# A change to a kernel

A Trainium2 kernel in raw Bass. Each change is traced through the code before it is run; then its result is given, and at the end why.

## The inputs

From the reference program:

~~~python
D_MODEL = 1024
BATCH = 1
SEQ = 256
DEPTH = 2
MLA_HEADS = 4
QK_NOPE_DIM = 128
QK_ROPE_DIM = 64
QK_HEAD_DIM = QK_NOPE_DIM + QK_ROPE_DIM
V_HEAD_DIM = 128
Q_LORA_RANK = 256
KV_LORA_RANK = 128
ROPE_THETA = 10000.0
SB_HEADS = 4
SB_HEAD_DIM = 128
D_FF = 2816
CONV_WIDTH = 3
BLOCK_Q = 128
SUB = 16
N_SUB = BLOCK_Q // SUB
EPS = 1e-6
N_MOD = 6
MLA_WIDTH = MLA_HEADS * V_HEAD_DIM
SB_WIDTH = SB_HEADS * SB_HEAD_DIM
IN_SPLITS = (Q_LORA_RANK, KV_LORA_RANK, QK_ROPE_DIM, SB_WIDTH, SB_WIDTH, SB_WIDTH, D_MODEL, D_MODEL)
D_IN = sum(IN_SPLITS)
IN_SPLIT_POINTS = [sum(IN_SPLITS[:i + 1]) for i in range(len(IN_SPLITS) - 1)]
GRID_W = 64
CTX_LEN = 256
HEAD_DIM = 64
N_HEADS_A = 8
N_KV_A = 2
N_HEADS_B = 8
N_KV_B = 2
BRANCH_WIDTH = 512
CONV_K = 3
WINDOW = 128
Q_BLOCK = 128
N_BRANCH = 3
N_EXPERTS = 16
EXPERT_HIDDEN = 1024
CAPACITY_FACTOR = 2
ROPE_BASE = 10000.0
NEG_INF = -1e30
KV_A = N_KV_A * HEAD_DIM
KV_B = N_KV_B * HEAD_DIM
KV_END = 2 * KV_A + 2 * KV_B
def setup_inputs(seed=0):
    out = dict(first_inputs(seed))
    for name, value in second_inputs(seed + 1).items():
        if name != "x":
            out[name + "_2"] = value
    return out
def setup_inputs(seed=0):
    import zlib
    import numpy as np
    out = dict(_drawn_inputs(seed))
    spreads = {}
    factors = {'g_norm1': 7.918,
     'b_in': 6.365,
     'g_q_lat': 8.0,
     'g_kv_lat': 8.0,
     'g_q_head': 8.0,
     'g_k_head': 8.0,
     'g_norm2': 5.15,
     'b_conv': 5.183,
     'ctx_2': 2.939,
     'g_mix_2': 5.053,
     'g_ffn_2': 17.013,
     'qg_a_2': 38.721,
     'kg_a_2': 37.868,
     'qg_b_2': 50.464,
     'kg_b_2': 58.255,
     'sink_b_2': 8.0}
    for name, (base, spread) in spreads.items():
        noise = np.random.default_rng([zlib.crc32(name.encode()), seed]).standard_normal(out[name].shape)
        drawn = base * np.exp(spread * noise) if base else spread * noise
        out[name] = __import__('jax').numpy.asarray(drawn.astype(out[name].dtype))
    for name, factor in factors.items():
        out[name] = (out[name] * factor).astype(out[name].dtype)
    return out
~~~

## The kernel

This version passes the check below. Parts that the changes do not touch are left out, as marked.

~~~python
from contextlib import ExitStack
import numpy as np
import concourse.bass as bass
from concourse import mybir
F32 = mybir.dt.float32
I32 = mybir.dt.int32
U32 = mybir.dt.uint32
ALU = mybir.AluOpType
ACT = mybir.ActivationFunctionType
AX = mybir.AxisListType.X
P = 128
T = 256
D = 1024
KT = D // P
SLOTS = 6
CH = 4096
EPS = 1e-6
FF = 2816
FT = FF // P
# ... lines 20 to 31 left out
def each(name, n):
    return [(name, i) for i in range(n)]
def shares(phase, site, t=0):
    def part(name, i, js, streams):
        return [(name, 4 * i + j, s) for j in js for s in streams]
    def run(name, tiles, streams):
# ... lines 38 to 44 stand in the diff
        if site == "second":
            return part("own", 7, range(4), (0,))
        if site == "heads":
            return part("own", 8 + t, range(4), (0,))
        c = t // 2
        if site == "up" and c < 2:
            return part("own", 10 + c, half, (0,))
        if site == "up" and c < 10:
            return part("next", c // 2 - 1, (2 * (c % 2) + t % 2,), (0,) if phase == "b0" else (0, 1))
        return []
    both = (0, 1) if phase == "d0" else (0,)
    if site == "a":
        return run("own", (16 + t,), both)
    if phase == "d0":
        if site == "b":
            return run("own", (24 + t,), both)
        if site == "c":
            return run("own", (36 + t,), both)
        return (run("own", range(33, 36), both) if t == 0 else []) + run("next", range(4 * t, 4 * t + 4), both)
    if site == "b":
        return run("own", range(24 + 2 * t, 26 + 2 * t) if t < 6 else (), both)
    if site == "c":
        return run("own", range(36 + 2 * t, 38 + 2 * t) if t < 6 else (), both)
    return []
# ... lines 69 to 123 left out
    return [("htok", 2 * tok) for tok in range(2 if layer else 4)]
def last_turns(layer):
    return [("htok", 2 * tok + 1) for tok in range(2 if layer else 4)]
def plan(phase):
# ... lines 128 to 134 stand in the diff
        out += each("br", 4) + [x for t in range(4, KT) for x in (("gates", t), ("br", t))]
        out += each("out", KT) + [("ss2", 0), ("up", 0), ("upv", 0)] + each("up", FT)[1:]
        out += [("ssx", 0)] * (phase == "b1") + each("down", KT)
    elif phase in ("d0", "d1"):
        layer = int(phase[1])
        out = [("ss1", 0)] + [("ssx", 0)] * layer + dense_jobs(layer) + branch_jobs("b", phase)
# ... lines 141 to 144 left out
    else:
# ... lines 146 to 149 left out
        for e in range(1, GROUP):
            out += [("eg", e), ("eu", e)]
            out += [("cols", 0)] + each("bc", 1 if phase[1] == "1" else 2) if g == 0 and e == 1 else []
            out += [("eh", e - 1), ("ey", e - 1)]
        out += [("eh", GROUP - 1), ("ey", GROUP - 1)] + (each("xs", KT) if g < GROUPS - 1 else [])
        out += each("scat", 2 * KT if phase == "e03" else KT)
        return each("pad", -len(out) % 8) + out
# ... lines 157 to 169 stand in the diff
    if phase[0] == "d":
        nexts = each("next", 4) if phase == "d0" else []
        return [("kv", 0), ("qa", 0), ("qb", 0), ("gatea", 0), ("own", 4), ("wa", 0), ("own", 5), ("gatea", 1), ("gateb", 0),
                ("own", 6), ("wb", 0), ("own", 7), ("gateb", 1), ("own", 8), ("conv", 0), ("conv", 1)] + nexts[:1] + \
            [("conv", 2)] + nexts[1:] + [("gatec", 0), ("wc", 0), ("own", 9), ("own", 10), ("gatec", 1), ("own", 11),
# ... lines 175 to 183 left out
NUMBER = {ph: {x: j for j, x in enumerate(PLANS[ph])} for ph in PHASES}
CONST = {}
ROUND = 12582912.0
TWO_PI = (6.28125, 0.0019350051879882812, 3.019916e-07)
PER = {
# ... lines 189 to 195 stand in the diff
    "b1": {
        "raw_ready": 8, "sq_ready": 18, "norm_log": 3, "root_ready": 6, "h_ready": 24, "act_step": 11,
        "log_ready": 1, "sb_ready": 4, "probs_ready": 8, "conv_ready": 22, "gate_ready": 22, "first_gate": 1,
        "gain_ready": 1, "up_ready": 1, "sum_ready": 2, "h_scaled": 24, "dve_step": 93, "softplus_ready": 1,
# ... lines 200 to 236 left out
NC_FIRST = CONST["window"][0]
NC_BOTH = CONST["rowhalf"][0]
NC_SECOND = NC_BOTH + NC_COLS - NC_FIRST
NC_ROOM = NC_FIRST + 1536
# ... lines 241 to 251 left out
class Book:
    def __init__(self, nc, ctx, per):
        self.nc, self.ctx, self.per = nc, ctx, per
        self.signals, self.engine, self.loop, self.seen, self.totals = [], None, None, {}, {}
    def semaphore(self, name):
        s = Signal(self, name)
        self.signals.append(s)
        return s
# ... lines 260 to 277 left out
class Signal:
    def __init__(self, book, name):
        self.book, self.name = book, name
        self.sem = book.ctx.enter_context(book.nc.semaphore(name))
        self.base = self.taken = self.made = self.all = 0
    def inc(self):
        self.made += 1
        self.all += 1
        return self.sem, 1
    def take(self, n=1):
        self.taken += n
        return self.sem, self.base + self.taken
    def skip(self, n=1):
        self.taken += n
class Rings:
    def __init__(self, nc, ctx):
        self.banks = [ctx.enter_context(nc.psum_tensor(f"bank{b}", [P, 512], F32)) for b in range(8)]
        self.full_sem = [ctx.enter_context(nc.semaphore(f"bank{b}_full")) for b in range(8)]
        self.free_sem = [ctx.enter_context(nc.semaphore(f"bank{b}_free")) for b in range(8)]
        self.slot_full = [ctx.enter_context(nc.semaphore(f"slot{s}_full")) for s in range(SLOTS)]
        self.slot_used = [ctx.enter_context(nc.semaphore(f"slot{s}_used")) for s in range(SLOTS)]
    def phase(self, name):
        self.name = name
        self.job0 = self.chunk0 = 0
        for ph in PHASES[:PHASES.index(name)]:
            self.job0 += len(PLANS[ph]) // 8
            self.chunk0 += CHUNKS[ph]
# ... lines 305 to 307 left out
    def bank(self, job, i=0):
        return self.banks[NUMBER[self.name][job, i] % 8]
    def full(self, job, i=0):
        b, n = self.use(job, i)
        return self.full_sem[b], n
    def free(self, job, i=0):
        b, n = self.use(job, i)
        return self.free_sem[b], n
    def filled(self, job, i=0):
        return self.full_sem[NUMBER[self.name][job, i] % 8], 1
# ... lines 318 to 323 stand in the diff
    def evac(self, job, i=0):
        b, n = self.use(job, i)
        return self.free_sem[b], n + 1
def two_stacks(nc, weights, held, const, par1, par2, c_rows, x_cols, positions, out, per):
    ctx = ExitStack()
    with ctx:
        def sb(name, shape, dt=F32):
            return ctx.enter_context(nc.sbuf_tensor(name, shape, dt))
        book = Book(nc, ctx, per)
        R = Rings(nc, ctx)
        ring = sb("ring", [P, SLOTS, CH])
        cst = sb("cst", [P, NC_ROOM])
# ... lines 336 to 338 left out
        mod_next = sb("mod_next", [P, 48, 2])
        mod = sb("mod", [P, 48, 2])
        gains = sb("gains", [P, KT, 2])
        small = sb("small", [P, 48])
        one1 = sb("one1", [1, P])
        X = sb("X", [P, KT, 2 * T])
# ... lines 345 to 353 left out
        ident, ones, block64 = const_of("ident"), const_of("ones"), const_of("block64")
# ... lines 355 to 367 left out
        def q1(L, name, j=0, w=1):
            at, _ = PAR1[name]
            return pars1[:, L, at + j:at + j + w]
# ... lines 371 to 373 left out
        def area(at, *shape):
            n = int(np.prod(shape))
            assert at + n <= WORK, (at, shape)
            a = work[:, at:at + n]
            if len(shape) == 2:
                a = a.rearrange("p (a b) -> p a b", a=shape[0])
            if len(shape) == 3:
                a = a.rearrange("p (a b c) -> p a b c", a=shape[0], b=shape[1])
            return a
        qf, kf = area(0, 6, T), area(1536, 6, T)
        sq = area(3072, 11, T)
        ms, rs = area(5888, 6, T), area(7424, 6, T)
        sp = area(8960, H1, 384)
        zm = area(10496, H1, 384)
        qsb, ksb = area(12032, H1, T), area(13056, H1, T)
        vmla = area(14080, 2, 512)
        krw, lat = h[:, 0, T:2 * T], h[:, 1:4, T:2 * T]
        latsq = h[:, 4:7, T:2 * T]
        vsb = X[:, 0:4, T:2 * T]
# ... lines 393 to 395 left out
        merged1 = area(8960, KT, T)
        sig1, tmp1 = area(11008, 2, 512), area(12032, 2, 512)
        hid = area(0, FT, T)
        conv1, sg1 = area(5632, 3, 512), area(7168, 2, T)
# ... lines 400 to 406 stand in the diff
        vt2 = area(2048, 4, 256)
        qf2, qb2 = area(3072, 4, 512), area(5120, 4, 512)
        y2 = {"a": qf2, "b": qb2, "c": area(0, 4, 512)}
        y2_first = {**y2, "c": area(3072, 4, 512)}
# ... lines 411 to 465 left out
        def blocks_of(places):
# ... lines 467 to 472 left out
            assert len(out) == CH // 512
            return out
        def weight_mix(n):
            at = (11264, 12800, 11264, 5120, 11264, 5120, 11264)[n]
# ... lines 477 to 494 stand in the diff
        held_in = [ctx.enter_context(nc.semaphore(f"held{n}_in")) for n in range(len(HELD_ALL))]
        vrow = room[:, 512:1536].rearrange("p (a b) -> p a b", a=2)
        posi = area(1280, T).bitcast(I32)
        csig = area(12032, 6, 512)
        craw = area(8960, 3 * D)[0:1]
        ang = area(0, 5, T)
        block = ctx.enter_context(nc.Block())
        @block.sync
# ... lines 503 to 519 stand in the diff
                        sp_.wait_ge(R.slot_used[s], i)
                        sp_.dma_start(ring[:, s, :], weights[bass.ds(i * SLOTS + s, 1)].rearrange("a p c -> (a p) c"))\
                           .then_inc(R.slot_full[s], 16)
            def single(c, arrived):
                s = c % SLOTS
                sp_.wait_ge(R.slot_used[s], c // SLOTS)
                if arrived is None:
                    sp_.dma_start(ring[:, s, :], weights[c]).then_inc(R.slot_full[s], 16)
                    return
                for j in range(4):
                    cols = slice(j * D, (j + 1) * D)
                    sp_.dma_start(ring[:, s, cols], weights[c, :, cols]).then_inc(arrived[j] if j < 3 else R.slot_full[s], 16)
# ... lines 532 to 541 left out
            for a, b in ((0, 4), (4, 7), (7, 8)):
                sp_.wait_ge(*R.evac("scat", b - 1))
                sp_.dma_start(out[:, a:b], X[:, a:b, 0:T]).then_inc(out_done, 16)
            sp_.wait_ge(out_done, 48)
        @block.gpsimd
        def _(pool):
# ... lines 548 to 551 left out
            pool.wait_ge(*R.evac("lat", 3))
# ... lines 553 to 556 left out
            pool.dma_start(X[:, :, T:2 * T], x_cols[:, 1]).then_inc(second_in, 16)
            pool.dma_start(cst[:, NC_BOTH:NC_SECOND], const[:, NC_FIRST:NC_COLS]).then_inc(second_in, 16)
# ... lines 559 to 598 left out
        def _(pe):
            book.start("PE")
            used = []
            def mm(o, l, r, start, stop, signal=None, turn=False):
                ins = nc.tensor.matmul(o, l, r, start=start, stop=stop, is_transpose=True) if turn else \
                    nc.tensor.matmul(o, l, r, start=start, stop=stop)
                if signal is not None:
                    ins.then_inc(*signal)
                elif used:
                    ins.then_inc(R.slot_used[used.pop(0) % SLOTS], 1)
            def product(job, i, groups):
                pe.wait_ge(*R.free(job, i))
                last = len(groups) - 1
                for g, (cols, terms) in enumerate(groups):
                    for n, (l, r) in enumerate(terms):
                        end = n == len(terms) - 1
                        mm(cols, l, r, n == 0, end, R.filled(job, i) if end and g == last else None)
            def turned(job, i, pieces):
                pe.wait_ge(*R.free(job, i))
# ... lines 618 to 621 left out
            def tile_of(c, k, j, w=512):
                return ring[:, c % SLOTS, k * w + j * P:k * w + (j + 1) * P]
            def sumsq(job, nt, each=1):
                pe.wait_ge(*R.free(job))
                bank = R.bank(job)
                for k in range(KT):
                    if k % each == 0:
                        pe.wait_ge(*tile_squared.take())
# ... lines 630 to 633 left out
            def from_h(job, i, c, j, nt, streams=0):
                pe.wait_ge(*R.free(job, i))
                bank = R.bank(job, i)
                for k in range(KT):
                    if streams:
                        pe.wait_ge(*h_ready.take(streams))
                    mm(bank[:, 0:nt], tile_of(c, k, j), h[:, k, 0:nt], k == 0, k == KT - 1,
                       R.filled(job, i) if k == KT - 1 else None)
            def from_raw(job, i, c, j, ready=None):
                pe.wait_ge(*R.free(job, i))
                for k in range(KT):
                    if ready:
# ... lines 646 to 669 stand in the diff
                        pe.wait_ge(*R.evac("lat", 3))
                        product("sslat", 0, [(bank[:, 0:T], [(ones, latsq[:, 0]), (ones, latsq[:, 1])]),
                                             (bank[:, T:512], [(ones, latsq[:, 2])])])
                for i in range(H1):
                    if i == 0:
                        pe.wait_ge(*R.evac("ksb", 3))
                    product("z", i, [(R.bank("z", i)[:, 0:T], [(ksb[:, i, 0:P], qsb[:, i, :])]),
                                     (R.bank("z", i)[:, T:384], [(ksb[:, i, P:T], qsb[:, i, P:T])])])
                pe.wait_ge(*R.loaded(low))
# ... lines 679 to 689 left out
                def head_squares(job, s0, rope):
                    for m in range(2):
                        pe.wait_ge(*R.free(job, m))
# ... lines 693 to 703 left out
                pe.wait_ge(*R.loaded(vs))
# ... lines 705 to 708 left out
                pe.wait_ge(*softplus_ready.take())
                for i in range(H1):
                    bank = R.bank("cum", i)
                    pe.wait_ge(*R.free("cum", i))
# ... lines 713 to 718 left out
                def both_gates(t):
                    cm, cs = R.chunk("gm", t // 4), R.chunk("gs", t // 4)
                    if t % 4 == 0:
                        pe.wait_ge(*R.loaded(cm))
                        pe.wait_ge(*R.loaded(cs))
# ... lines 724 to 729 left out
                for i in range(H1):
                    pe.wait_ge(*sb_ready.take())
                    bank = R.bank("sb_v", i)
                    if i == 0:
                        pe.wait_ge(*R.evac("vsb", 1))
                    pe.wait_ge(*R.free("sb_v", i))
# ... lines 736 to 738 left out
                def two_scores(i0):
                    for i in range(i0, i0 + 4):
                        hd, qt = divmod(i, 2)
                        n = (qt + 1) * P
                        pe.wait_ge(*R.free("s", i))
# ... lines 744 to 771 left out
                wm, ws = R.chunk("wm"), R.chunk("ws")
# ... lines 773 to 849 left out
            def dense(layer):
# ... lines 851 to 974 left out
                for s in range(nt // T):
                    rows = slice(32 * s, 32 * s + 16)
# ... lines 977 to 1010 left out
            def gate_pair(b, t):
# ... lines 1012 to 1019 left out
                first = n == 0
# ... lines 1021 to 1058 left out
            def experts(layer, g):
# ... lines 1060 to 1150 left out
                if last and layer == 0:
# ... lines 1152 to 1154 left out
                    def squares_of(s, tiles):
                        R.phase("d1")
                        job = ("ss1", "ssx")[s]
                        for t in tiles:
                            if t == 0:
                                pe.wait_ge(*R.free(job))
                            pe.wait_ge(*tile_squared.take())
# ... lines 1162 to 1182 left out
            pe.wait_ge(*one_ready.take())
# ... lines 1184 to 1200 left out
        def _(act):
# ... lines 1202 to 1209 left out
            def settle(ins):
                ins.then_inc(*act_step.inc())
                act.wait_ge(*act_step.take())
            def squares(job, nt, signal, tiles=range(KT)):
                for t in tiles:
                    act.wait_ge(*R.evac(job, t))
                    A(h[:, t, 0:nt], X[:, t, 0:nt], ACT.Square).then_inc(*signal.inc())
            def squares_few(layer, nt, tiles):
                room = few[layer].shape[1]
                for t in tiles:
                    act.wait_ge(*R.evac("out", t))
                    if t == room or t > room + 1:
                        act.wait_ge(*square_added.take())
                    A(few[layer][:, t % room, 0:nt], X[:, t, 0:nt], ACT.Square).then_inc(*sq_ready.inc())
            def squares_raw(job, tile0, signal, ready):
                for t in range(KT):
                    act.wait_ge(*R.evac(job, t))
                    A(h[:, t, 0:T], X[:, t, 0:T], ACT.Square).then_inc(*signal.inc())
                    if t == 0:
                        act.wait_ge(*gain_ready.take())
                        A(raw[:, :, T:T + 1], mod[:, tile0:tile0 + KT, 0:1], ACT.Copy)
                    A(raw[:, t, 0:T], X[:, t, 0:T], ACT.Identity, scale=gains[:, t, 0:1]).then_inc(*ready.inc())
            def norm_root(job, r, t):
                act.wait_ge(*R.full(job))
                A(r, R.bank(job)[:, 0:r.shape[1]], ACT.Ln, bias=const_of("eps"), scale=1.0 / D).then_inc(*norm_log.inc())
                act.wait_ge(*norm_log.take())
                settle(A(r, r, ACT.Exp, scale=-0.5))
                A(t, r, ACT.Square).then_inc(*root_ready.inc())
            def root(m, r, t):
                settle(A(r, m, ACT.Ln))
                settle(A(r, r, ACT.Exp, scale=-0.5))
                A(t, r, ACT.Square).then_inc(*root_ready.inc())
            def shifts(tile0, streams):
                for k in range(KT):
                    for s in streams:
                        act.wait_ge(*h_scaled.take())
# ... lines 1246 to 1259 stand in the diff
                    A(latsq[:, j] if j < 3 else sq[:, 10], bank, ACT.Square, bias=q1(L, "b_lat", j)).then_inc(*R.freed("lat", j))
                for job, to in (("qsb", qsb), ("ksb", ksb)):
                    for j in range(4):
                        act.wait_ge(*R.full(job, j))
                        A(to[:, j], R.bank(job, j)[:, 0:T], ACT.Identity, bias=q1(L, "b_" + job, j)).then_inc(*R.freed(job, j))
                    if job == "qsb":
                        act.wait_ge(*R.evac("sslat"))
                        root(ms[:, 0:2], rs[:, 0:2], sq[:, 0:2])
                if L == 0:
                    for n in range(2):
                        act.wait_ge(*angle_ready.take())
                        A(trig[:, n], ang[:, 1 + n], ACT.Sin).then_inc(*angles_done.inc())
# ... lines 1272 to 1275 left out
                A(sp[:, :, :], sp[:, :, :], ACT.Ln, bias=1.0).then_inc(*log_ready.inc())
                for j in range(10):
# ... lines 1278 to 1281 left out
                    A(sq[:, s], bank, ACT.Square).then_inc(*R.freed(job, i))
# ... lines 1283 to 1288 left out
                def both_gates(t):
# ... lines 1290 to 1294 left out
                    A(sig1[:, t % 2, T:512], bank[:, T:512], func, bias=q1(L, "b_gs", t)).then_inc(*R.freed("gates", t))
                act.wait_ge(*sb_ready.take(H1))
                both_gates(0)
                for i in range(H1):
                    act.wait_ge(*R.full("sb_v", i))
                    A(ysb[:, i], R.bank("sb_v", i)[:, 0:T], ACT.Copy).then_inc(*R.freed("sb_v", i))
                for job, i in mla_heads():
                    if job == "gates":
                        if i == 1:
                            both_gates(i)
                        elif i == 2:
# ... lines 1306 to 1308 left out
                            A(sig1[:, :, :], sig1[:, :, :], ACT.Sigmoid).then_inc(*first_gate.inc())
                    elif job == "s":
                        n, u = (i % 2 + 1) * P, i % 4
                        act.wait_ge(*top_ready.take())
                        A(sc1[:, u, 0:n], sc1[:, u, 0:n], ACT.Exp, bias=small[:, 4 + u:5 + u],
                          accum_out=small[:, 8 + u:9 + u]).then_inc(*probs_ready.inc())
                    elif job == "turn":
                        act.wait_ge(*R.full("turn", i))
                        A(pt1[:, i % 2], R.bank("turn", i)[:, 0:384], ACT.Copy).then_inc(*R.freed("turn", i))
                    else:
                        act.wait_ge(*R.full("mla_v", i))
                        A(ymla[:, i], R.bank("mla_v", i)[:, 0:T], ACT.Copy).then_inc(*R.freed("mla_v", i))
# ... lines 1321 to 1327 left out
                for p in range(FT + 1):
                    if p < FT:
                        act.wait_ge(*(R.full("up", p) if p else up_ready.take()))
# ... lines 1331 to 1333 left out
                        for half in range(2):
                            i = half * FT + p
                            ins = A(cv[:, half * T:(half + 1) * T], up_of(p, half), ACT.Identity,
                                    scale=q1(L, "cw", 2 * 2 * FT + i), bias=q1(L, "cb", i))
# ... lines 1338 to 1527 left out
        def _(dve):
            book.start("DVE")
            TS, TT, STT = nc.vector.tensor_scalar, nc.vector.tensor_tensor, nc.vector.scalar_tensor_tensor
            def settle(ins):
                ins.then_inc(*dve_step.inc())
                dve.wait_ge(*dve_step.take())
            def wide(a, n=2):
                return a.unsqueeze(1).to_broadcast([P, n, a.shape[1]])
            def modulate(jobs, junk, front=None):
                for n, (name, t, s) in enumerate(jobs):
                    c = R.chunk(name, t // 4)
                    if n == 0 and front is not None:
                        dve.wait_ge(front, 16)
                    elif n == 0 or jobs[n - 1][1] // 4 != t // 4:
                        dve.wait_ge(*R.loaded(c))
                    row = crow[:, 0] if R.name in ("a0", "b0") or R.name == "b1" and name == "own" else crow[:, 1 + s]
                    to = mod_next if name == "next" else mod
                    tile = ring[:, c % SLOTS, (t % 4) * D:(t % 4 + 1) * D]
                    first = n + 1 < len(jobs) and jobs[n + 1][1] == t
                    ins = STT(junk[:, :] if first else tile, tile, 1.0, row, ALU.mult, ALU.mult, accum_out=to[:, t, s:s + 1])
                    if first:
                        ins.then_inc(*product_done.inc())
                    elif n and jobs[n - 1][1] == t:
                        dve.wait_ge(*product_done.take())
                    if (n == len(jobs) - 1 or jobs[n + 1][1] // 4 != t // 4) and t % 4 == 3:
                        ins.then_inc(R.slot_used[c % SLOTS], 1)
            def biased(b_ada, t0, n):
                settle(TT(mod[:, t0:t0 + n], mod[:, t0:t0 + n], b_ada[:, t0:t0 + n].unsqueeze(2).to_broadcast([P, n, 2]), ALU.add))
            def modulation(b_ada, g, signal=dve_step):
                settle(TT(mod[:, 0:16], mod_next[:, 0:16], b_ada[:, 0:16].unsqueeze(2).to_broadcast([P, 16, 2]), ALU.add))
                gain(g, 8, signal)
            def gain(g, tile0, signal=dve_step):
                settle_to(STT(gains[:, :, :], mod[:, tile0:tile0 + 8], 1.0, g.unsqueeze(2).to_broadcast([P, KT, 2]), ALU.add, ALU.mult), signal)
# ... lines 1561 to 1592 left out
            def add_square(k, nt, ready):
                if k >= 0:
                    dve.wait_ge(*sq_ready.take())
                if k >= 1:
                    dense = R.name[0] == "d"
                    own = few[int(R.name[1])] if dense else h
# ... lines 1599 to 1615 left out
            def first_stack(L):
                if L:
                    norm("ss1", ms[:, 0], rs[:, 0], sq[:, 0], (0,))
                    for j in range(2):
                        dve.wait_ge(*R.full("lat", j))
                        TT(shifted[:, j:j + 1], R.bank("lat", j)[:, T:T + 1], q1(L, "b_lat", j), ALU.add)
                        TT(lat[:, j], R.bank("lat", j)[:, 0:T], rs[:, 0], ALU.mult).then_inc(*R.freed("lat", j))
# ... lines 1623 to 1625 left out
                dve.wait_ge(*R.full("sslat"))
                mean(ms[:, 0], R.bank("sslat")[:, 0:T], 256, "sslat")
                mean(ms[:, 1], R.bank("sslat")[:, T:512], 128, "sslat").then_inc(*R.freed("sslat"))
                dve.wait_ge(*R.evac("sslat"))
# ... lines 1630 to 1633 left out
                for i in range(H1):
                    dve.wait_ge(*R.full("z", i))
                    STT(zm[:, i], R.bank("z", i)[:, 0:384], SC_SB, const_of("past"), ALU.mult, ALU.add).then_inc(*R.freed("z", i))
                dve.wait_ge(*R.evac("z", H1 - 1))
                if L == 0:
                    dve.wait_ge(*angles_done.take(2))
                    settle(TS(trig[:, 1], trig[:, 1], const_of("sign"), None, ALU.mult))
                modulate(shares(R.name, "second"), spent)
                dve.wait_ge(*log_ready.take())
                STT(sp[:, :, :], zm[:, :, :], 0.0, sp[:, :, :], ALU.max, ALU.add).then_inc(*softplus_ready.inc())
# ... lines 1644 to 1661 left out
                for i in range(2):
                    dve.wait_ge(*R.full("vsb", i))
                    TT(X[:, 2 * i:2 * i + 2, T:2 * T], R.bank("vsb", i)[:, :].rearrange("p (a b) -> p a b", a=2),
                       vrow[:, L].rearrange("p (a b) -> p a b", a=2), ALU.add).then_inc(*R.freed("vsb", i))
# ... lines 1666 to 1678 left out
                def scores(i):
# ... lines 1680 to 1682 left out
                    STT(sc1[:, u, 0:n], R.bank("s", i)[:, 0:n], SC_MLA, mask, ALU.mult, ALU.add).then_inc(*R.freed("s", i))
                    dve.wait_ge(*R.evac("s", i))
                    settle(nc.vector.tensor_reduce(small[:, u:u + 1], sc1[:, u, 0:n], AX, ALU.max))
                    TS(small[:, 4 + u:5 + u], small[:, u:u + 1], -1.0, None, ALU.mult).then_inc(*top_ready.inc())
                def normed(i):
# ... lines 1688 to 1690 left out
                    TS(sc1[:, u, 0:n], sc1[:, u, 0:n], small[:, 12 + u:13 + u], None, ALU.mult).then_inc(*probs_normed.inc())
# ... lines 1692 to 1698 left out
                for t in range(KT):
                    dve.wait_ge(*R.full("br", t))
                    if t == 0:
                        dve.wait_ge(*first_gate.take())
                    elif t >= 2:
                        dve.wait_ge(*R.evac("gates", t))
# ... lines 1705 to 1710 stand in the diff
                norm("ss2", ms[:, 0], rs[:, 0], ms[:, 2], (0,))
                firsts = [R.bank(job) for job in ("up", "upv")]
                for n, job in enumerate(("up", "upv")):
                    dve.wait_ge(*R.full(job))
                    nc.vector.tensor_copy(shifted[:, n:n + 1], firsts[n][:, T:T + 1])
# ... lines 1716 to 1748 left out
                if L:
                    dve.wait_ge(second_in, 48)
                    modulation(q2(0, "b_ada", 0, 48), q2(0, "g1", 0, 8))
                    dve.wait_ge(*sq_ready.take(2))
# ... lines 1753 to 1765 left out
            def dense(layer):
# ... lines 1767 to 1883 left out
                rows = 32 * (nt // T) - 16
# ... lines 1885 to 1949 left out
            def settle_to(ins, signal):
                ins.then_inc(*signal.inc())
                dve.wait_ge(*signal.take())
# ... lines 1953 to 1972 left out
            def mix_weights(n):
# ... lines 1974 to 1981 left out
                TT(s4, a12, s2, ALU.subtract).then_inc(*weights_mixed.inc())
            def gate_pair(n, share, nt):
# ... lines 1984 to 1986 left out
                dve.wait_ge(*base_kept.take())
# ... lines 1988 to 1999 left out
                dve.wait_ge(*gates_open.take())
# ... lines 2001 to 2057 left out
            nc.vector.memset(one1[:, :], 1.0).then_inc(*one_ready.inc())
            nc.vector.memset(mod_next[:, :, :], 0.0)
            settle(nc.vector.memset(mod[:, :, :], 0.0))
            R.phase("a0")
            def rows(js):
                for j in js:
                    dve.wait_ge(*c_ready.take())
# ... lines 2065 to 2070 stand in the diff
                modulate(jobs[2:], spent)
            rows((0, 1))
# ... lines 2073 to 2079 stand in the diff
            for L in range(2):
# ... lines 2081 to 2097 stand in the diff
                R.phase(f"d{layer}")
                dense(layer)
                for g in range(GROUPS):
                    R.phase(PASSES[layer][g])
                    experts(layer, g)
# ... lines 2103 to 2114 left out
def chunks_of(i, stack, l):
    out = {}
    def put(name, a):
        out.update({(name, n): c for n, c in enumerate(a)})
    if stack == 1:
        w = i["w_in"][l]
        put("lat", chunked(np.concatenate([w[:, 0:448], w[:, 384:448]], 1), 512))
        for name, a in (("qsb", 448), ("ksb", 960), ("vsb", 1472)):
            put(name, chunked(w[:, a:a + 512], 512))
        uq = i["w_uq"][l].reshape(256, 4, 192)
        uq = np.concatenate([uq[:, :, :128].reshape(256, 512), uq[:, :, 128:].reshape(256, 256)], 1)
        ukv = i["w_ukv"][l].reshape(128, 4, 2, 128).transpose(0, 2, 1, 3).reshape(128, 1024)
        put("low", padded(np.concatenate([chunked(uq, 768), chunked(ukv, 1024)], 2)))
        put("gm", chunked(w[:, 1984:3008], 512))
        put("gs", chunked(w[:, 3008:4032], 512))
        put("wm", chunked(i["w_branch_mla"][l], 1024))
        put("ws", chunked(i["w_branch_sb"][l], 1024))
        put("out", chunked(i["w_out"][l], 512))
        put("up", chunked(i["w_up"][l].reshape(D, 2, 11, 256).transpose(0, 2, 1, 3).reshape(D, 2 * FF), 512))
        put("down", np.concatenate([padded(chunked(i["w_down"][l][a:a + 1024, half:half + 512], 512))
                                    for half in (0, 512) for a in range(0, FF, 1024)]))
        return out
    w, wb = i["w_in_2"][l], i["w_branch_2"][l]
    put("kv", chunked(w[:, 0:512], 512))
    put("qa", chunked(w[:, 512:1024], 512))
    put("qb", chunked(w[:, 1024:1536], 512))
    put("conv", chunked(w[:, 1536:3072].reshape(D, 3, 4, 128)[:, [1, 2, 0]].transpose(0, 2, 1, 3).reshape(D, 1536), 512))
    for n, b in enumerate("abc"):
        put("gate" + b, chunked(w[:, 3072 + n * 1024:3072 + (n + 1) * 1024], 512))
        put("w" + b, chunked(wb[n], 1024))
    put("out", chunked(i["w_out_2"][l], 512))
    return out
def stream(i):
    ada = [np.asarray(a).T.reshape(12, 4, P, D).transpose(0, 2, 1, 3).reshape(12, P, CH) for a in (*i["w_ada"], *i["w_ada_2"])]
    out, kept = [ada[0][0:4]], []
    for phase, l, stack in (("b0", 0, 1), ("b1", 1, 1), ("d0", 0, 2), ("e00", 0, 0), ("d1", 1, 2), ("e10", 1, 0)):
        if stack:
            named = chunks_of(i, stack, l)
            here = 2 * (stack - 1) + l
            named.update({("own", n): c for n, c in enumerate(ada[here])})
            named.update({("next", n): c for n, c in enumerate(ada[here + 1])} if here < 3 else {})
            out.append(np.stack([named[x] for x in CHUNK_PLANS[phase]]))
# ... lines 2157 to 2165 left out
def params(i):
    f = feature_cols
    b = i["b_in"]
    lat = np.concatenate([b[:, 0:448], b[:, 384:448]], 1)
    heads = lambda g: np.concatenate([f(g[:, :128]), f(np.concatenate([g[:, 128:], g[:, 128:]], 1))], -1)
# ... lines 2171 to 2180 left out
def kernel(**inputs):
# ... lines 2182 to 2185 left out
    streamed, kept = stream(i)
# ... lines 2187 to 2200 left out
~~~

## The check

Each version is built for the chip and then run in the instruction-level simulator with its race detector on. The run must end, and the outputs must be finite and agree with the reference within bounds. A version can fail by a data race, a semaphore race, a deadlock, NaN or inf, wrong values, a read of memory that it has not written, or a refusal by the build. The simulator fills memory that was never written with NaN and refuses most reads of bytes that still belong to an earlier tile.

## Change 1, to the kernel above

~~~diff
--- before.py
+++ after.py
@@ -38,7 +38,10 @@
         return [(name, j, s) for j in tiles for s in streams]
     half = (0, 1) if t % 2 == 0 else (2, 3)
     if phase == "a0":
-        return [x for i in range(4) for x in part("next", i, range(4), (0,))]
+        return [x for i in (2, 3, 0, 1) for x in part("next", i, range(4), (0,))]
+    if phase == "b0" and site in ("first", "second", "heads", "branches"):
+        chunks = {"first": (4, 5), "second": (6,), "heads": (7 + t,), "branches": (9,) if t == 3 else ()}[site]
+        return [x for i in chunks for x in part("own", i, range(4), (0,))]
     if phase[0] == "b":
         if site == "first":
             return [x for i in range(4, 7) for x in part("own", i, range(4), (0,))]
@@ -128,7 +131,9 @@
     if phase == "a0":
         return each("row", 6) + each("pad", 2)
     if phase[0] == "b":
-        out = [("ss1", 0)] + each("lat", 4) + each("qsb", 4) + [("sslat", 0)] + each("ksb", 4) + each("z", 4)
+        out = [("ss1", 0)] + each("lat", 4)
+        out += [("shrow", 0), ("qsb", 0), ("shcol", 0)] + each("qsb", 4)[1:] if phase == "b0" else each("qsb", 4)
+        out += [("sslat", 0)] + each("ksb", 4) + each("z", 4)
         out += each("q", 6) + each("k", 4) + each("vmla", 2) + each("ssq", 2) + each("ssk", 2) + each("vsb", 2)
         out += each("cum", 4) + [("swap", 0), ("swap", 1), ("gates", 0)] + each("sb_v", 4)
         out += mla_heads()
@@ -157,13 +162,18 @@
     return out + each("pad", -len(out) % 8)
 HELD = {"e00": [("gu", 3), ("gu", 6), ("gu", 7)], "e10": [("gu", 3), ("gu", 6), ("gu", 7), ("dn", 0), ("dn", 1)]}
 HELD_ALL = [(phase, x) for phase in ("e00", "e10") for x in HELD[phase]]
+AHEAD = [("next", 2), ("next", 3), ("lat", 0), ("next", 0), ("next", 1), ("qsb", 0)]
 def plan_chunks(phase):
     if phase == "a0":
-        return each("next", 4)
-    if phase[0] == "b":
+        return AHEAD
+    if phase == "b0":
+        out = [("own", 4), ("ksb", 0), ("own", 5), ("low", 0), ("own", 6), ("vsb", 0), ("own", 7), ("own", 8),
+               ("gm", 0), ("gs", 0), ("wm", 0), ("ws", 0), ("own", 9), ("gm", 1), ("gs", 1), ("out", 0), ("out", 1)]
+    elif phase == "b1":
         out = [("lat", 0), ("own", 4), ("qsb", 0), ("own", 5), ("ksb", 0), ("own", 6), ("low", 0), ("own", 7),
                ("vsb", 0), ("own", 8), ("own", 9), ("gm", 0), ("gs", 0), ("wm", 0), ("ws", 0),
                ("gm", 1), ("gs", 1), ("out", 0), ("out", 1)]
+    if phase[0] == "b":
         for c in range(11):
             out += [("up", c)] + ([("own", 10 + c)] if c < 2 else [("next", c // 2 - 1)] if c in (2, 4, 6, 8) else [])
         return out + each("down", 6)
@@ -189,7 +199,7 @@
     "b0": {
         "raw_ready": 8, "angles_done": 2, "sq_ready": 16, "norm_log": 2, "root_ready": 5, "h_ready": 16,
         "act_step": 10, "log_ready": 1, "sb_ready": 4, "probs_ready": 8, "conv_ready": 22, "gate_ready": 22,
-        "first_gate": 1, "gain_ready": 2, "up_ready": 1, "sum_ready": 1, "h_scaled": 16, "dve_step": 108,
+        "first_gate": 1, "gain_ready": 3, "shift_known": 1, "up_ready": 1, "sum_ready": 1, "h_scaled": 16, "dve_step": 108,
         "softplus_ready": 1, "lat_ready": 1, "q_scaled": 1, "k_scaled": 1, "q_ready": 1, "k_ready": 1,
         "top_ready": 8, "probs_normed": 8, "merged_ready": 8, "hid_ready": 22, "angle_ready": 2,
     },
@@ -318,6 +328,8 @@
     def freed(self, job, i=0):
         return self.free_sem[NUMBER[self.name][job, i] % 8], 1
     def chunk(self, name, i=0):
+        if self.name == "b0" and name in ("lat", "qsb"):
+            return AHEAD.index((name, i))
         return self.chunk0 + CHUNK_PLANS[self.name].index((name, i))
     def loaded(self, c):
         return self.slot_full[c % SLOTS], 16 * (c // SLOTS + 1)
@@ -400,7 +412,8 @@
         spent = area(14080, D)
         qsum = area(13568, 512)
         raw = area(11008, KT, T + 1)
-        shifted = small[:, 40:42]
+        shifted = small[:, 40:44]
+        front_raw, shift_row = X[:, :, T:2 * T], area(13568, 512)
         room = cst[:, NC_FIRST:NC_FIRST + 1536]
         trig = room[:, 0:512].rearrange("p (a b) -> p a b", a=2)
         kf2, kg2 = area(0, 2, 512), area(1024, 2, 512)
@@ -477,18 +490,19 @@
             return [area(at + 512 * i, 4, P) for i in range(3)]
         def weight_part(c, j, m, k):
             return ring[:, c % SLOTS, :].rearrange("p (k f) -> p k f", k=8)[:, 4 * k:4 * k + 4, (j + m) * P:(j + m + 1) * P]
-        names = ("weights_mixed", "tokens_mixed", "gates_open", "base_kept", "head_squared", "square_added", "raw_ready", "next_raw", "gain_ready", "up_ready", "matrix_ready", "shift_ready", "picks_ready", "one_ready", "angles_done", "logits_copied", "sq_ready", "tile_squared", "sum_ready", "next_sum", "norm_log", "root_ready", "h_scaled", "h_ready", "act_step", "dve_step", "log_ready", "k_moved",
+        names = ("weights_mixed", "tokens_mixed", "gates_open", "base_kept", "head_squared", "square_added", "raw_ready", "next_raw", "shift_known", "gain_ready", "up_ready", "matrix_ready", "shift_ready", "picks_ready", "one_ready", "angles_done", "logits_copied", "sq_ready", "tile_squared", "sum_ready", "next_sum", "norm_log", "root_ready", "h_scaled", "h_ready", "act_step", "dve_step", "log_ready", "k_moved",
                  "softplus_ready", "lat_ready", "q_scaled", "k_scaled", "sb_ready", "q_ready", "k_ready", "top_ready",
                  "probs_ready", "probs_normed", "merged_ready", "conv_ready", "gate_ready", "hid_ready", "c_ready", "product_done",
                  "angle_ready", "rows_ready", "picked_ready", "egate_ready", "logits_ready", "affinities_ready",
                  "parts_ready", "values_ready", "first_gate", "moved_by_act", "moved_by_dve")
-        (weights_mixed, tokens_mixed, gates_open, base_kept, head_squared, square_added, raw_ready, next_raw, gain_ready, up_ready, matrix_ready, shift_ready, picks_ready, one_ready, angles_done, logits_copied, sq_ready, tile_squared, sum_ready, next_sum, norm_log, root_ready, h_scaled, h_ready, act_step, dve_step, log_ready, k_moved, softplus_ready,
+        (weights_mixed, tokens_mixed, gates_open, base_kept, head_squared, square_added, raw_ready, next_raw, shift_known, gain_ready, up_ready, matrix_ready, shift_ready, picks_ready, one_ready, angles_done, logits_copied, sq_ready, tile_squared, sum_ready, next_sum, norm_log, root_ready, h_scaled, h_ready, act_step, dve_step, log_ready, k_moved, softplus_ready,
          lat_ready, q_scaled, k_scaled, sb_ready, q_ready, k_ready, top_ready, probs_ready, probs_normed,
          merged_ready, conv_ready, gate_ready, hid_ready, c_ready, product_done, angle_ready, rows_ready, picked_ready,
          egate_ready, logits_ready, affinities_ready, parts_ready, values_ready, first_gate, moved_by_act, moved_by_dve) = [book.semaphore(n) for n in names]
         c_in, const_in, par_in, x_in, second_in, pos_in, out_done = [ctx.enter_context(nc.semaphore(n)) for n in (
             "c_in", "const_in", "par_in", "x_in", "second_in", "pos_in", "out_done")]
         front_in = [ctx.enter_context(nc.semaphore(f"front{n}_in")) for n in range(4)]
+        lat_in = ctx.enter_context(nc.semaphore("lat_in"))
         bias_in = ctx.enter_context(nc.semaphore("bias_in"))
         tables_in = ctx.enter_context(nc.semaphore("tables_in"))
         quarter_in = [[ctx.enter_context(nc.semaphore(f"quarter{layer}{n}_in")) for n in range(3)] for layer in range(2)]
@@ -503,17 +517,16 @@
         def _(sp_):
             book.start("SP")
             sp_.dma_start(craw, c_rows).then_inc(c_in, 16)
-            for s in range(SLOTS):
-                if s < 4:
-                    sp_.dma_start(ring[:, s, 0:CH // 2], weights[s, :, 0:CH // 2]).then_inc(front_in[s], 16)
+            for s, half_in in enumerate((front_in[0], front_in[1], lat_in, front_in[2], front_in[3], None)):
+                if half_in is not None:
+                    sp_.dma_start(ring[:, s, 0:CH // 2], weights[s, :, 0:CH // 2]).then_inc(half_in, 16)
                     sp_.dma_start(ring[:, s, CH // 2:CH], weights[s, :, CH // 2:CH]).then_inc(R.slot_full[s], 16)
                 else:
                     sp_.dma_start(ring[:, s, :], weights[s]).then_inc(R.slot_full[s], 16)
-                if s == 1:
+                if s == 0:
                     sp_.dma_start(cst[:, 0:NC_BOTH], const[:, 0:NC_BOTH]).then_inc(const_in, 16)
                     sp_.dma_start(X[:, :, 0:T], x_cols[:, 0]).then_inc(x_in, 16)
-                if s == 4:
-                    sp_.dma_start(cst[:, NC_BOTH:NC_FIRST], const[:, NC_BOTH:NC_FIRST]).then_inc(tables_in, 16)
+            sp_.dma_start(cst[:, NC_BOTH:NC_FIRST], const[:, NC_BOTH:NC_FIRST]).then_inc(tables_in, 16)
             def repeated(first, end):
                 with sp_.Fori(first, end) as i:
                     for s in range(SLOTS):
@@ -646,24 +659,48 @@
                         pe.wait_ge(*ready.take())
                     mm(R.bank(job, i)[:, 0:T + 1], tile_of(c, k, j), raw[:, k], k == 0, k == KT - 1,
                        R.filled(job, i) if k == KT - 1 else None)
+            def unshifted():
+                c = R.chunk("lat")
+                for j in range(4):
+                    pe.wait_ge(*R.free("lat", j))
+                    for k in range(KT):
+                        if j == 0:
+                            if k == 0:
+                                pe.wait_ge(lat_in, 16)
+                            if k == 4:
+                                pe.wait_ge(*R.loaded(c))
+                            pe.wait_ge(*next_raw.take())
+                        mm(R.bank("lat", j)[:, 0:T], tile_of(c, k, j), front_raw[:, k], k == 0, k == KT - 1,
+                           R.filled("lat", j) if k == KT - 1 else None)
+                pe.wait_ge(*shift_known.take())
+                pe.wait_ge(*R.free("shrow"))
+                for k in range(KT):
+                    g = k % 4
+                    mm(R.bank("shrow")[32 * g:32 * g + 32, :], mod[:, k, 0:1].to_broadcast([P, 32]),
+                       ring[:, c % SLOTS, k * 512:(k + 1) * 512], k < 4, k >= 4, R.filled("shrow") if k == KT - 1 else None)
+                used.append(c)
             def first_stack(L):
                 if L == 0:
                     sumsq("ss1", T, 4)
-                pe.wait_ge(*R.loaded(R.chunk("lat")))
-                if L:
+                    unshifted()
+                else:
+                    pe.wait_ge(*R.loaded(R.chunk("lat")))
                     from_raw("lat", 0, R.chunk("lat"), 0, next_raw)
                     sumsum("ss1", qsum[:, 0:T], next_sum)
                     from_raw("lat", 1, R.chunk("lat"), 1)
-                first = 2 if L else 0
-                for j in range(first, 4):
-                    from_h("lat", j, R.chunk("lat"), j, T, 1 if j == first else 0)
-                used.append(R.chunk("lat"))
+                    for j in range(2, 4):
+                        from_h("lat", j, R.chunk("lat"), j, T, 1 if j == 2 else 0)
+                    used.append(R.chunk("lat"))
                 low, vs = R.chunk("low"), R.chunk("vsb")
                 for job in ("qsb", "ksb"):
                     c = R.chunk(job)
                     pe.wait_ge(*R.loaded(c))
                     for j in range(4):
-                        from_h(job, j, c, j, T)
+                        from_h(job, j, c, j, T, 1 if L == j == 0 and job == "qsb" else 0)
+                        if L == j == 0 and job == "qsb":
+                            pe.wait_ge(*R.evac("shrow"))
+                            product("shcol", 0, [(R.bank("shcol")[:, n:n + 1], [(shift_row[:, n * P:(n + 1) * P], ones[:, 0:1])])
+                                                 for n in range(4)])
                     used.append(c)
                     if job == "qsb":
                         bank = R.bank("sslat")
@@ -1246,14 +1283,24 @@
                         A(h[:, k, s * T:(s + 1) * T], h[:, k, s * T:(s + 1) * T], ACT.Identity,
                           bias=mod[:, tile0 + k, s:s + 1]).then_inc(*h_ready.inc())
             def first_stack(L):
+                if L == 0:
+                    act.wait_ge(*gain_ready.take())
+                    for t in range(KT):
+                        A(front_raw[:, t], X[:, t, 0:T], ACT.Identity, scale=gains[:, t, 0:1]).then_inc(*next_raw.inc())
                 norm_root("ss1", rs[:, 0], sq[:, 0])
+                if L == 0:
+                    act.wait_ge(*shift_known.take())
                 shifts(0, (0,))
-                if L:
-                    for j in range(2):
-                        act.wait_ge(*R.evac("lat", j))
-                        A(latsq[:, j], lat[:, j], ACT.Square, bias=shifted[:, j:j + 1])
-                        A(lat[:, j], lat[:, j], ACT.Identity, bias=shifted[:, j:j + 1])
-                for j in range(2 if L else 0, 4):
+                if L == 0:
+                    act.wait_ge(*R.full("shrow"))
+                    A(shift_row[:, :], R.bank("shrow")[:, :], ACT.Copy).then_inc(*R.freed("shrow"))
+                    act.wait_ge(*R.evac("shcol"))
+                for j in range(2 if L else 4):
+                    act.wait_ge(*R.evac("lat", j))
+                    own = lat[:, j] if j < 3 else krw
+                    A(latsq[:, j] if j < 3 else sq[:, 10], own, ACT.Square, bias=shifted[:, j:j + 1])
+                    A(own, own, ACT.Identity, bias=shifted[:, j:j + 1])
+                for j in range(2 if L else 4, 4):
                     act.wait_ge(*R.full("lat", j))
                     bank = R.bank("lat", j)[:, 0:T]
                     A(lat[:, j] if j < 3 else krw, bank, ACT.Identity, bias=q1(L, "b_lat", j))
@@ -1705,6 +1752,7 @@
                     TT(tmp1[:, t % 2], R.bank("br", t)[:, :], sig1[:, t % 2], ALU.mult).then_inc(*R.freed("br", t))
                     dve.wait_ge(*R.evac("br", t))
                     TT(merged1[:, t], tmp1[:, t % 2, 0:T], tmp1[:, t % 2, T:512], ALU.add).then_inc(*merged_ready.inc())
+                    modulate(shares(R.name, "branches", t), spent)
                 biased(q1(L, "b_ada", 0, 48), 16, 24)
                 gain(q1(L, "g2", 0, 8), 32, gain_ready)
                 residual("out", 16, 1, sum_ready)
@@ -2065,6 +2113,8 @@
                     TT(crow[:, j // 2, 512 * (j % 2):512 * (j % 2) + 512], R.bank("row", j)[:, :], csig[:, j], ALU.mult)\
                         .then_inc(*R.freed("row", j))
                 dve.wait_ge(*R.evac("row", js[-1]))
+            def wide_bias(t0, n):
+                return q1(0, "b_ada", t0, n).unsqueeze(2).to_broadcast([P, n, 2])
             def chunk_sums(i):
                 jobs = shares("a0", "")[4 * i:4 * i + 4]
                 modulate(jobs[:2], spent, front_in[i])
@@ -2073,7 +2123,6 @@
             chunk_sums(0)
             rows((2, 3))
             chunk_sums(1)
-            chunk_sums(2)
             dve.wait_ge(par_in, 16)
             dve.wait_ge(x_in, 16)
             dve.wait_ge(const_in, 16)
@@ -2081,17 +2130,26 @@
                 book.enter(f"b{L}")
                 R.phase(f"b{L}")
                 if L == 0:
+                    settle(nc.vector.memset(small[:, 0:1], 0.0))
+                    settle(TT(mod[:, 8:16], mod_next[:, 8:16], wide_bias(8, 8), ALU.add))
+                    gain(q1(0, "g1", 0, 8), 8, gain_ready)
+                    R.phase("a0")
+                    rows((4, 5))
+                    R.phase("b0")
                     rooted("ss1", ms[:, 0], rs[:, 0], sq[:, 0])
-                    R.phase("a0")
-                    chunk_sums(3)
-                    settle(nc.vector.memset(small[:, 0:1], 0.0))
-                    modulation(q1(0, "b_ada", 0, 48), q1(0, "g1", 0, 8))
-                    R.phase("b0")
                     apply_root(rs[:, 0], (0,))
                     R.phase("a0")
-                    rows((4, 5))
+                    chunk_sums(2)
+                    chunk_sums(3)
+                    R.phase("b0")
+                    settle(nc.vector.memset(small[:, 0:1], 0.0))
+                    settle_to(TT(mod[:, 0:8], mod_next[:, 0:8], wide_bias(0, 8), ALU.add), shift_known)
+                    for j in range(4):
+                        dve.wait_ge(*R.full("lat", j))
+                        TT(lat[:, j] if j < 3 else krw, R.bank("lat", j)[:, 0:T], rs[:, 0], ALU.mult).then_inc(*R.freed("lat", j))
+                    dve.wait_ge(*R.full("shcol"))
+                    STT(shifted, R.bank("shcol")[:, 0:4], 1.0 / 32, q1(0, "b_lat", 0, 4), ALU.mult, ALU.add).then_inc(*R.freed("shcol"))
                     dve.wait_ge(tables_in, 16)
-                    R.phase("b0")
                 first_stack(L)
                 book.leave(f"b{L}")
             for layer in range(2):
~~~

### Trace

1. The diff in order.
- `shares`: a0 order is next 2, 3, 0, 1; b0 gets its own chunk-to-site map, with a "branches" site.
- `plan`: b0 adds jobs `shrow` and `shcol` (PSUM bank use moves).
- `plan_chunks`: a0 becomes `AHEAD`, six chunks; b0 loses `("lat", 0)` and `("qsb", 0)`.
- `PER`: b0 `gain_ready` 3, `shift_known` 1.
- `chunk`: lat and qsb in b0 map into `AHEAD`.
- Buffers: `shifted` widens to four columns; `front_raw` is X's second half; `shift_row` is work 13568..14080.
- Semaphores: `shift_known`, `lat_in`.
- SP: split loads for slots 0 to 4, whole load for slot 5.
- PE: `unshifted`, `shrow` by quadrants, then `shcol`.
- ACT: `front_raw`, copy of `shrow`, shifted lat passes.
- DVE: "branches" modulate, reordered a0 sums, root applied to lat, `shcol` evacuation.

2. a0 sums. `shares` gives tiles 8..11, 12..15, 0..3, 4..7. `AHEAD.index` gives chunks 0, 1, 3, 4. SP gives `front_in[0..3]` to slots 0, 1, 3, 4 and `lat_in` to slot 2. `chunk_sums(2)` waits `front_in[2]`, which is slot 3, chunk `("next", 0)`. Device-side indices agree. With one stream `first` is always false, so `spent` is not written, and csig 4 and 5 at 14080..15104 survive until `rows((4, 5))`.

3. PSUM. b0 numbers: ss1 0, lat 1..4, shrow 5, qsb0 6, shcol 7, qsb1 bank 0. Could lat 3 in bank 4 wait for ever on row 4? DVE runs `rows((4, 5))` before `rooted`, needing nothing from `unshifted`. It is evacuated in time. The row producers are in left-out lines that the diff does not touch, and the old order already needed them ahead of lat 3.

4. `shrow`. k=0 writes partitions 0:32 with start true, k=3 writes 96:128, and k=4 returns to 0:32 with start false. The Trainium skill's PSUM page makes the zero region one bank by the written quadrants, so start at k=1 does not clear quadrant 0. Each quadrant holds 32 equal rows of two k terms. `shcol` sums 128 rows, 32 times the total, and `1.0 / 32` restores it. Output starts 0, 32, 64 and 96 are legal column tiles. Arithmetic is right.

5. `shift_row` at 13568 overlaps `ksb[2]` (13056+512). PE reads it in `shcol` before its ksb jobs, and ACT writes `ksb[2]` only after `R.full("ksb", 2)`. Closed.

6. Signals. `dve_step`: before, memset, TT and gain made 3; now memset, TT and memset make 3, so 108 holds. `gain_ready` gains one, 2 to 3. ACT makes 8 `next_raw` and PE takes 8; the take for b1 comes later. `h_ready` takes 8, moved to qsb j=0. `shift_known` is made once, waited by PE and ACT at 1.

7. Circular wait? ACT needs `gain_ready`, makes `next_raw`, then the root. DVE needs the root, does sums 2 and 3, makes `shift_known`. PE finishes lat 0..3 on `next_raw`, the loads and the bank frees of step 3, then waits `shift_known`. DVE's lat reads need `R.full("lat", j)`, and `shcol` needs ACT's copy of `shrow`, which needs only `shift_known` and h. PE's qsb 0 needs h through `h_ready`, which ACT makes before the copy. No cycle.

8. Who puts lat and qsb at ring chunks 2 and 5? SP executes `ring[:, s, 0:CH // 2] <- weights[s, :, 0:CH // 2]` for s=0..5, straight from the DRAM array. The host builds it in `stream`: `out, kept = [ada[0][0:4]], []`, then for b0 `out.append(np.stack([named[x] for x in CHUNK_PLANS[phase]]))`. No hunk alters these lines.

9. Contents by index. weights[0..3] are ada chunks 0, 1, 2, 3. weights[4] is b0 plan item 0, `("own", 4)`, and weights[5] is `("ksb", 0)`. The device expects next 2, next 3, lat 0, next 0, next 1, qsb 0. Every one of the first six differs: lat would multiply `ada` chunk 2, and the scale tiles 8..11 would be summed from ada chunk 0.

10. Middle trip: device chunk 6 is b0 plan item 0, `("own", 4)`, while weights[6] is plan item 2, `("own", 5)`. The stream stays two positions behind the device for b0 and all later phases.

11. Counts. The old b0 list before "up" has 19 entries and the new has 17. Device: before 4 + 19, now 6 + 17, both 23. Host: before 4 + 19 = 23, now 4 + 17 = 21. Later phases use the same plans. Layer 0's lat and qsb are never placed in the stream by the printed code, since they are in neither `ada[0][0:4]` nor the b0 plan.

12. End of stream. If the DRAM tensor takes its size from the streamed array, the last two device indices lie past its end. Any end padding and the declared shape lie in lines left out (2157 to 2165, 2182 to 2200). Padding would leave finite wrong values; without it, two chunk reads fall outside the array if SP issues them.

13. Weighing. The on-chip reordering closes: quadrant accumulation, bank frees and signals agree. The host stream disagrees with the device's chunk table on every schedule, two chunks short and misordered. The values cannot be right; the likelier first report is the out-of-bounds access to `weights`, with a plain value mismatch next if the array is padded.

Verdict before the run: it reads memory that it has not written, or goes out of bounds (chance of passing: 7 in 100).

### Result

The version failed with a data race.

~~~text
RaceCondition: Single-core race (core 0)
READ(h) without proper synchronization with prior op WRITE(h) which is Activation instruction #29, but this READ is only synchronized with Activation instructions through #28.
Prior Instruction I-8981 : ACT Activation wait:S[bank1_free]>=3 out=[dt.float32@h_set+2304:[[4096, 128], [1, 256]]] in=[dt.float32@h_set+768:[[4096, 128], [1, 256]], dt.float32@small_set+40:[[48, 128], [1, 1]], 1, 0] func=ActivationFunctionType.Square 
Current Instruction I-395 :  PE Matmult wait:S[bank3_free]>=3 out=[dt.float32@bank3_set:[[512, 128], [1, 256]]] in=[dt.float32@h_set+2304:[[4096, 128], [1, 256]], dt.float32@cst_set+128:[[3109, 128], [1, 128]]] start_tensor_calc=True stop_tensor_calc=False tile_size=(128, 128) tile_position=(0, 0)  update:S[slot5_used]++1
~~~

## Trying a fix

The prior line, ACT I-8981, squares `lat[:, 0]` into h at 2304 = 4*512+256, `latsq[:, 0]`, after `bank1_free` >= 3. The current line, PE I-395, reads it for `sslat` into bank 3, knowing ACT only through #28. `R.evac("lat", 3)` used to follow ACT's squares; the change makes DVE's multiply free that bank, so the wait precedes ACT's squares and bias passes. PE needs a completion from ACT's last lat pass; waiting there also orders DVE's later `sslat` work. A new signal keeps the bank frees intact. The phase of the pool's `lat` wait is set in lines left out.

Steps 8 to 11 also hold: `stream` still sends four `ada` chunks first, and nowhere `lat` or `qsb`. The front must follow `AHEAD`.

~~~diff
--- before.py
+++ after.py
@@ -200,5 +200,5 @@
         "raw_ready": 8, "angles_done": 2, "sq_ready": 16, "norm_log": 2, "root_ready": 5, "h_ready": 16,
         "act_step": 10, "log_ready": 1, "sb_ready": 4, "probs_ready": 8, "conv_ready": 22, "gate_ready": 22,
-        "first_gate": 1, "gain_ready": 3, "shift_known": 1, "up_ready": 1, "sum_ready": 1, "h_scaled": 16, "dve_step": 108,
+        "first_gate": 1, "gain_ready": 3, "shift_known": 1, "lat_squared": 1, "up_ready": 1, "sum_ready": 1, "h_scaled": 16, "dve_step": 108,
         "softplus_ready": 1, "lat_ready": 1, "q_scaled": 1, "k_scaled": 1, "q_ready": 1, "k_ready": 1,
         "top_ready": 8, "probs_normed": 8, "merged_ready": 8, "hid_ready": 22, "angle_ready": 2,
@@ -495,9 +495,9 @@
                  "probs_ready", "probs_normed", "merged_ready", "conv_ready", "gate_ready", "hid_ready", "c_ready", "product_done",
                  "angle_ready", "rows_ready", "picked_ready", "egate_ready", "logits_ready", "affinities_ready",
-                 "parts_ready", "values_ready", "first_gate", "moved_by_act", "moved_by_dve")
+                 "parts_ready", "values_ready", "first_gate", "moved_by_act", "moved_by_dve", "lat_squared")
         (weights_mixed, tokens_mixed, gates_open, base_kept, head_squared, square_added, raw_ready, next_raw, shift_known, gain_ready, up_ready, matrix_ready, shift_ready, picks_ready, one_ready, angles_done, logits_copied, sq_ready, tile_squared, sum_ready, next_sum, norm_log, root_ready, h_scaled, h_ready, act_step, dve_step, log_ready, k_moved, softplus_ready,
          lat_ready, q_scaled, k_scaled, sb_ready, q_ready, k_ready, top_ready, probs_ready, probs_normed,
          merged_ready, conv_ready, gate_ready, hid_ready, c_ready, product_done, angle_ready, rows_ready, picked_ready,
-         egate_ready, logits_ready, affinities_ready, parts_ready, values_ready, first_gate, moved_by_act, moved_by_dve) = [book.semaphore(n) for n in names]
+         egate_ready, logits_ready, affinities_ready, parts_ready, values_ready, first_gate, moved_by_act, moved_by_dve, lat_squared) = [book.semaphore(n) for n in names]
         c_in, const_in, par_in, x_in, second_in, pos_in, out_done = [ctx.enter_context(nc.semaphore(n)) for n in (
             "c_in", "const_in", "par_in", "x_in", "second_in", "pos_in", "out_done")]
@@ -706,4 +706,6 @@
                         bank = R.bank("sslat")
                         pe.wait_ge(*R.evac("lat", 3))
+                        if L == 0:
+                            pe.wait_ge(*lat_squared.take())
                         product("sslat", 0, [(bank[:, 0:T], [(ones, latsq[:, 0]), (ones, latsq[:, 1])]),
                                              (bank[:, T:512], [(ones, latsq[:, 2])])])
@@ -1300,5 +1302,7 @@
                     own = lat[:, j] if j < 3 else krw
                     A(latsq[:, j] if j < 3 else sq[:, 10], own, ACT.Square, bias=shifted[:, j:j + 1])
-                    A(own, own, ACT.Identity, bias=shifted[:, j:j + 1])
+                    ins = A(own, own, ACT.Identity, bias=shifted[:, j:j + 1])
+                    if j == 3:
+                        ins.then_inc(*lat_squared.inc())
                 for j in range(2 if L else 4, 4):
                     act.wait_ge(*R.full("lat", j))
@@ -2205,5 +2209,7 @@
 def stream(i):
     ada = [np.asarray(a).T.reshape(12, 4, P, D).transpose(0, 2, 1, 3).reshape(12, P, CH) for a in (*i["w_ada"], *i["w_ada_2"])]
-    out, kept = [ada[0][0:4]], []
+    ahead = chunks_of(i, 1, 0)
+    ahead.update({("next", n): c for n, c in enumerate(ada[0])})
+    out, kept = [np.stack([ahead[x] for x in AHEAD])], []
     for phase, l, stack in (("b0", 0, 1), ("b1", 1, 1), ("d0", 0, 2), ("e00", 0, 0), ("d1", 1, 2), ("e10", 1, 0)):
         if stack:
~~~

ACT's last lat pass raises `lat_squared` once and PE takes it once before `sslat`, so all three squares are ordered; ACT needs only `shcol`, which PE issues earlier, so no cycle arises. `PER` lists the one increment. The host front now holds six chunks in device order, restoring 23 before "up". Left-out users of the old `lat` frees, the counting of `next_raw` across phases, and later reordered reads could still fail. Chance of passing: 63 in 100.

The patched version passed the check.

The run confirms the two mends together: `lat_squared` orders `sslat` behind ACT's squares, and the six-chunk front feeds the device. Neither was tested alone, and the patched version was not run on a chip. It cures, giving up only the chance to start `sslat` before ACT's fourth lat pass. "ACT needs only `shcol`" leaves out its waits for `R.evac("lat", j)`; DVE frees those banks before it frees `shcol`'s, so there is still no cycle. "Nowhere `lat` or `qsb`" holds for layer 0 only, since the `b1` plan still lists its own.

## Why change 1 failed

A wait orders its reader only behind what the signalling engine had finished, or had itself waited for, when it signalled. The message shows this, and the Trainium skill's architecture page calls unsynchronised access to one memory a real hazard. Before the change ACT's Square itself carried `R.freed("lat", j)`. For L = 1 ACT still frees lat 2 and 3 after squaring lat 0 and 1. A chip could read stale squares.

Second rule: the host must stack chunks in the order in which the device indexes them.

The trace in hindsight. No step visited the `sslat` wait, `pe.wait_ge(*R.evac("lat", 3))`, which the kernel prints directly below the lines that a changed hunk covers. Step 7 asked only whether the waits form a cycle, and step 6 only whether counts match. Step 13 then declared that "bank frees and signals agree", assuming that a free still means what it used to. The diff moves that free to DVE while the `sslat` product reads ACT's `latsq`, which was enough to see the race.

Steps 8 to 11 are right about a second fault in `stream`. The patched version repairs it with `np.stack([ahead[x] for x in AHEAD])`. Step 12's out-of-bounds read was left conditional, yet step 13 ranked it first. No report shows it, and the values of the failing version were not run past the race. Two details are false without changing those conclusions. Step 7 says that ACT's copy of `shrow` needs only `shift_known` and h, but it also waits for `R.full("shrow")`. Step 8 gives the half-width load for s=0..5, but slot 5 is loaded whole.

To carry over. When a bank's evacuation moves to another engine, list every wait on that bank's free semaphore and check what else the old signaller had finished by then, here ACT's writes to `latsq`.
